# A change to a kernel

A Trainium2 kernel in Tile. Each change is traced through the code before it is run; then its result is given, and at the end why.

## The inputs

From the reference program:

~~~python
D_MODEL = 1024
BATCH = 1
SEQ = 512
DEPTH = 2
DA_HEADS = 4
DA_QK_DIM = 64
DA_V_DIM = 2 * DA_QK_DIM
RET_HEADS = 4
RET_QK_DIM = 64
RET_V_DIM = 64
RET_CHUNK = 128
SC_WIDTH = 256
SC_GROUPS = 4
CONV_W = 3
D_FF = 2816
REL_BUCKETS = 32
REL_MAX_DIST = 128
ROPE_THETA = 10000.0
Q_BLOCK = 128
EPS = 1e-6
N_BRANCH = 3
DA_QK_W = DA_HEADS * 2 * DA_QK_DIM
DA_V_W = DA_HEADS * DA_V_DIM
RET_QK_W = RET_HEADS * RET_QK_DIM
RET_V_W = RET_HEADS * RET_V_DIM
IN_SPLITS = (DA_QK_W, DA_QK_W, DA_V_W,
             RET_QK_W, RET_QK_W, RET_V_W, RET_V_W,
             SC_WIDTH, SC_WIDTH, SC_WIDTH,
             N_BRANCH * D_MODEL)
IN_WIDTH = 2 * DA_QK_W + DA_V_W + 2 * RET_QK_W + 2 * RET_V_W + 3 * SC_WIDTH + N_BRANCH * D_MODEL
kernel_name = "hybrid_gated_diffattn_retention_shortconv"
_drawn_inputs = setup_inputs
def setup_inputs(seed: int = 0) -> dict:
    key = jax.random.key(seed)
    ks = jax.random.split(key, 24)
    f32 = jnp.float32
    nrm = lambda k, shape, s: jax.random.normal(k, shape, f32) * s
    gain = lambda k, shape: 1.0 + 0.05 * jax.random.normal(k, shape, f32)
    return {
        "x": nrm(ks[0], (BATCH, SEQ, D_MODEL), 1.0),
        "rel_bias": nrm(ks[1], (REL_BUCKETS, DA_HEADS), 0.5),
        "norm_mix_g": gain(ks[2], (DEPTH, D_MODEL)),
        "w_in": nrm(ks[3], (DEPTH, D_MODEL, IN_WIDTH), D_MODEL ** -0.5),
        "b_gate": nrm(ks[4], (DEPTH, N_BRANCH * D_MODEL), 0.02),
        "da_q_norm_g": gain(ks[5], (DEPTH, DA_QK_DIM)),
        "da_k_norm_g": gain(ks[6], (DEPTH, DA_QK_DIM)),
        "da_lambda": nrm(ks[7], (DEPTH, 4, DA_QK_DIM), 0.1),
        "da_subln_g": gain(ks[8], (DEPTH, DA_V_DIM)),
        "ret_norm_g": gain(ks[9], (DEPTH, RET_V_DIM)),
        "sc_conv_w": nrm(ks[10], (DEPTH, CONV_W, SC_WIDTH), CONV_W ** -0.5),
        "sc_conv_b": nrm(ks[11], (DEPTH, SC_WIDTH), 0.02),
        "w_branch_da": nrm(ks[12], (DEPTH, DA_V_W, D_MODEL), DA_V_W ** -0.5),
        "w_branch_ret": nrm(ks[13], (DEPTH, RET_V_W, D_MODEL), RET_V_W ** -0.5),
        "w_branch_sc": nrm(ks[14], (DEPTH, SC_WIDTH, D_MODEL), SC_WIDTH ** -0.5),
        "w_out": nrm(ks[15], (DEPTH, D_MODEL, D_MODEL), 0.5 * D_MODEL ** -0.5),
        "norm_ffn_g": gain(ks[16], (DEPTH, D_MODEL)),
        "w_ffn_in": nrm(ks[17], (DEPTH, D_MODEL, 2 * D_FF), D_MODEL ** -0.5),
        "ffn_conv_w": nrm(ks[18], (DEPTH, CONV_W, D_FF), CONV_W ** -0.5),
        "ffn_conv_b": nrm(ks[19], (DEPTH, D_FF), 0.02),
        "w_ffn_out": nrm(ks[20], (DEPTH, D_FF, D_MODEL), 0.5 * D_FF ** -0.5),
    }
def setup_inputs(seed=0):
    import zlib
    import numpy as np
    out = dict(_drawn_inputs(seed))
    spreads = {}
    factors = {'b_gate': 8.0,
     'da_q_norm_g': 3.538,
     'da_k_norm_g': 3.935,
     'da_subln_g': 3.94,
     'ret_norm_g': 4.405,
     'sc_conv_b': 7.136,
     'ffn_conv_b': 7.273}
    for name, (base, spread) in spreads.items():
        noise = np.random.default_rng([zlib.crc32(name.encode()), seed]).standard_normal(out[name].shape)
        drawn = base * np.exp(spread * noise) if base else spread * noise
        out[name] = __import__('jax').numpy.asarray(drawn.astype(out[name].dtype))
    for name, factor in factors.items():
        out[name] = (out[name] * factor).astype(out[name].dtype)
    return out
~~~

## The kernel

This version passes the check below.

~~~python
import math
from contextlib import ExitStack
import numpy as np
import concourse.bass as bass
import concourse.tile as tile
from concourse import mybir
from concourse.masks import make_identity
from concourse._compat import with_exitstack
F32 = mybir.dt.float32
F32R = mybir.dt.float32r
I32 = mybir.dt.int32
AF = mybir.ActivationFunctionType
ALU = mybir.AluOpType
AX = mybir.AxisListType
PSUM = bass.MemoryType.PSUM
DRAM = bass.MemoryType.DRAM
P = 128
D = 1024
S = 512
DEPTH = 2
KT = D // P
ST = S // P
H = 4
DFF = 2816
FT = DFF // P
GROUPS = (8, 7, 7)
BUCKETS = 32
MAX_DIST = 128
EPS = 1e-6
BIG = 1.0e30
NTU = 30
STATS = 2
SOME = 5
COVER = 3.9
DONE = object()
HL = 3
G_MIX, G_FFN, B_GATE, G_Q, G_K, G_SUB, G_RET = 0, 8, 16, 40, 41, 42, 43
SC_W, SC_B, FF_W, FF_B, NPAR = 44, 50, 52, 118, 140
@with_exitstack
def trunk(ctx, tc, xT, wr, wh, wt, wda, wret, wsc, wo, wf, w2, par, lamp, relb, onehot, mask, rope, gtab, out):
    nc = tc.nc
    V, A, G, T = nc.vector, nc.scalar, nc.gpsimd, nc.tensor
    cp = ctx.enter_context(tc.tile_pool(name="cp", bufs=1))
    wp = ctx.enter_context(tc.tile_pool(name="wp", bufs=3))
    tp = ctx.enter_context(tc.tile_pool(name="tp", bufs=1))
    sp = ctx.enter_context(tc.tile_pool(name="sp", bufs=4))
    pm = ctx.enter_context(tc.tile_pool(name="pm", bufs=4, space=PSUM))
    pa = ctx.enter_context(tc.tile_pool(name="pa", bufs=4, space=PSUM))
    dr = ctx.enter_context(tc.tile_pool(name="dr", bufs=1, space=DRAM))
    def temp(name, w=S):
        return tp.tile([P, w], F32, tag="s", name=name, bufs=7, padded_shape=[P, S])
    def gslot(name):
        return tp.tile([P, S], F32, tag="g", name=name, bufs=10)
    def pairN(name):
        return tp.tile([P, 2, S], F32R, tag="N", name=name, bufs=10)
    def pairA(name, w=S):
        return tp.tile([P, 2, w], F32R, tag="aT", name=name, bufs=2, padded_shape=[P, 2, S])
    def wide(name, dt=F32R):
        return tp.tile([P, ST, 256], dt, tag="N", name=name, bufs=10)
    def run(steps):
        for _ in steps:
            pass
    def weave(first, second):
        due = 0.0
        for _ in first:
            due += COVER
            while due > 0.0:
                cost = next(second, None)
                if cost is None:
                    break
                due -= cost
        run(second)
    def staggered(tasks):
        t = 0
        while tasks:
            live = []
            for start, task in tasks:
                if start <= t and next(task, DONE) is DONE:
                    continue
                live.append((start, task))
            tasks = live
            t += 1
            yield
    def small(n, name):
        return sp.tile([P, n], F32, tag=f"s{n}", name=name, bufs=8)
    def main(name):
        return pm.tile([P, S], F32, tag="main", name=name)
    def aux(name):
        return pa.tile([P, S], F32, tag="aux", name=name)
    def weights(src, name):
        n = src.shape[1]
        with tc.high_priority():
            raw = wp.tile([P, n], F32, tag="raw", bufs=2, name="raw_" + name, padded_shape=[P, D])
            nc.sync.dma_start(raw, src)
            tag, bufs = ("", HL) if 2 * n > D else ("b", 2)
            hi, lo = [
                wp.tile([P, n], F32R, tag=t + tag, name=f"{t}_{name}", padded_shape=[P, D if n > D // 2 else D // 2], bufs=bufs)
                for t in ("hi", "lo")
            ]
            A.copy(hi, raw)
            V.tensor_tensor(lo, raw, hi.bitcast(F32), ALU.subtract)
        return hi, lo
    def mm3(o, a, b, start, stop):
        T.matmul(o, a[0], b[0], start=start, stop=False)
        T.matmul(o, a[0], b[1], start=False, stop=False)
        T.matmul(o, a[1], b[0], start=False, stop=stop)
    def split(src, hi, lo, g=None):
        if g is None:
            A.copy(hi, src)
            V.tensor_tensor(lo, src, hi.bitcast(F32), ALU.subtract)
        else:
            A.activation(hi, src, AF.Copy, scale=g)
            V.scalar_tensor_tensor(lo, src, g, hi.bitcast(F32), ALU.mult, ALU.subtract)
        return hi, lo
    def split2(src, t, g=None):
        n = src.shape[-1]
        return split(src, t[:, 0, :n], t[:, 1, :n], g)
    ident = cp.tile([P, P], F32, name="ident")
    make_identity(nc, ident)
    ones = cp.tile([P, P], F32, name="ones")
    G.memset(ones, 1.0)
    warm = cp.tile([P, 1], F32, name="warm")
    A.activation(warm, ones[:, 0:1], AF.Tanh)
    pars = []
    for l in range(DEPTH):
        p_ = cp.tile([P, NPAR], F32, name=f"par{l}")
        with tc.high_priority():
            nc.sync.dma_start(p_, par[l])
        pars.append(p_)
    x = [cp.tile([P, S], F32, name=f"x{k}") for k in range(KT)]
    def load_x(k):
        with tc.high_priority():
            nc.sync.dma_start(x[k], xT[:, k])
    rope_t = cp.tile([P, 2, ST, 64], F32, name="rope_t")
    gtab_t = cp.tile([P, ST, 8], F32, name="gtab_t")
    mask_t = cp.tile([P, P], F32, name="mask_t")
    bias_t = cp.tile([P, H, S], F32, name="bias_t")
    def constants():
        nc.sync.dma_start(gtab_t, gtab)
        nc.sync.dma_start(rope_t, rope)
        nc.sync.dma_start(mask_t, mask)
    def biases():
        rb = cp.tile([BUCKETS + 1, H], F32, name="rb")
        V.memset(rb[BUCKETS : BUCKETS + 1], -BIG)
        G.dma_start(rb[:BUCKETS], relb)
        line = dr.tile([H, 640], F32, name="line")
        for a, b in ((0, 512), (512, 640)):
            oh = temp(f"oh{a}", b - a)[: BUCKETS + 1]
            G.dma_start(oh, onehot[:, a:b])
            ps = aux(f"psb{a}")
            T.matmul(ps[:H, : b - a], rb, oh, start=True, stop=True)
            row = temp(f"line{a}", b - a)[:H]
            V.tensor_copy(row, ps[:H, : b - a])
            G.dma_start(line[:, a:b], row)
        skew = dr.tile([H, P * 640], F32, name="skew")
        G.dma_start(skew.rearrange("h (p n) -> h p n", n=640), line.unsqueeze(1).broadcast_to([H, P, 640]))
        src = skew[:, 127 : 127 + 639 * P].rearrange("h (p n) -> p h n", n=639)
        G.dma_start(bias_t, src[:, :, :S])
    pads = [cp.tile([P, S + 2], F32, name=f"pad{i}") for i in range(2)]
    for t in pads:
        G.memset(t[:, 0:2], 0.0)
    state = cp.tile([P, 2, ST - 1, P], F32R, name="state")
    G.memset(state.bitcast(F32), 0.0)
    qz = [cp.tile([P, ST, 2, P], F32R, name=f"qz{a}") for a in range(2)]
    for t in qz:
        G.memset(t.bitcast(F32), 0.0)
    def rsqrt(f, v, n, name):
        t = sp.tile([P, n], F32, tag=f"nt{n}", name=f"nt{name}", bufs=2)
        V.tensor_scalar(t.bitcast(I32), v.bitcast(I32), 1, None, ALU.logical_shift_right)
        V.tensor_scalar(f.bitcast(I32), t.bitcast(I32), -1.0, float(0x5F3759DF), ALU.mult, ALU.add)
        for _ in range(3):
            V.scalar_tensor_tensor(t, f, -0.5, f, ALU.mult, ALU.mult)
            V.tensor_tensor(t, t, v, ALU.mult)
            V.scalar_tensor_tensor(f, t, 1.5, f, ALU.add, ALU.mult)
    def split_x(l, which, name, k):
        hi = cp.tile([P, S], F32R, tag=f"xh{k}", name=f"xh{k}_{name}")
        lo = cp.tile([P, S], F32R, tag=f"xl{k}", name=f"xl{k}_{name}")
        return split(x[k], hi, lo, pars[l][:, which + k : which + k + 1])
    def norm_x(name):
        ss = temp(f"ss{name}")
        A.activation(ss, x[0], AF.Square)
        for k in range(1, KT):
            sq = temp(f"sq{k}{name}")
            A.activation(sq, x[k], AF.Square)
            V.tensor_tensor(ss, ss, sq, ALU.add)
        ps = aux(f"pss{name}")
        for st in range(ST):
            T.matmul(ps[:, st : st + 1], ss[:, st * P : (st + 1) * P], ones[:, 0:1], start=True, stop=True)
        ms = small(4, f"ms{name}")
        V.tensor_scalar(ms, ps[:, 0:4], 1.0 / D, EPS, ALU.mult, ALU.add)
        r = sp.tile([P, 4], F32, tag="r", name=f"r{name}", bufs=2)
        rsqrt(r, ms, 4, name)
        diag = temp(f"diag{name}")
        for st in range(ST):
            V.tensor_scalar(diag[:, st * P : (st + 1) * P], ident, r[:, st : st + 1], None, ALU.mult)
        pr = aux(f"pr{name}")
        T.matmul(pr, ones, diag, start=True, stop=True)
        rB = sp.tile([P, S], F32, tag="rB", name=f"rB{name}", bufs=1)
        A.copy(rB, pr)
        return r, rB
    def project(xg, ps, w):
        for k, xk in enumerate(xg):
            sl = slice(k * P, (k + 1) * P)
            mm3(ps, (w[0][:, sl], w[1][:, sl]), xk, k == 0, k == len(xg) - 1)
    def rms_cols(sq, n, scale, name):
        ms = small(n, f"ms{name}")
        V.tensor_reduce(ms, sq, AX.X, ALU.add)
        s = scale if isinstance(scale, float) else scale
        V.tensor_scalar(ms, ms, s, EPS, ALU.mult, ALU.add)
        f = small(n, f"f{name}")
        rsqrt(f, ms, n, name)
        return f
    def transposes(src, name):
        ps = aux(name)
        for st in range(ST):
            T.transpose(ps[:, st * P : (st + 1) * P], src(st), ident)
        return ps
    def conv(dst, padt, wcol, bcol):
        A.activation(dst, padt[:, 2 : S + 2], AF.Identity, bias=bcol, scale=wcol(2))
        V.scalar_tensor_tensor(dst, padt[:, 1 : S + 1], wcol(1), dst, ALU.mult, ALU.add)
        V.scalar_tensor_tensor(dst, padt[:, 0:S], wcol(0), dst, ALU.mult, ALU.add)
    def layer(l):
        pt = pars[l]
        L = f"L{l}"
        lam_init = 0.8 - 0.6 * math.exp(-0.3 * l)
        xg = []
        if l:
            xg = [split_x(l, G_MIX, f"m{L}", k) for k in range(KT)]
        def natural(src, w, name, evacuate):
            ps = [main(f"pn{name}{st}")[:, :w] for st in range(ST)]
            for u in range(4):
                new = range(len(xg), min(KT, (2, 4, KT, KT)[u]))
                for k in new:
                    load_x(k)
                hi, lo = weights(src[u], f"n{name}{u}")
                with tc.high_priority():
                    for k in new:
                        xg.append(split_x(l, G_MIX, f"m{L}", k))
                for st in range(ST):
                    cols = slice(st * P, (st + 1) * P)
                    for j in range(2):
                        k = 2 * u + j
                        sl = slice(j * w, (j + 1) * w)
                        mm3(
                            ps[st],
                            (xg[k][0][:, cols], xg[k][1][:, cols]),
                            (hi[:, sl], lo[:, sl]),
                            k == 0,
                            k == KT - 1,
                        )
                    if u == 3:
                        evacuate(st, ps[st])
                yield w / 100.0
        rr = []
        g8 = lambda t: t.rearrange("p (g d) -> p g d", d=64)
        def evacuate_rqk(st, ps):
            pre = temp(f"pre{st}{L}")
            V.tensor_tensor(g8(pre), g8(ps), rret[:, st].unsqueeze(2).broadcast_to([P, 8, 64]), ALU.mult)
            t = gslot(f"rr{st}{L}")
            tb = temp(f"tb{st}{L}")
            cs = rope_t[:, 0, st].unsqueeze(1).broadcast_to([P, 8, 64])
            sn = rope_t[:, 1, st].unsqueeze(1).broadcast_to([P, 8, 64])
            V.tensor_tensor(g8(t), g8(pre), cs, ALU.mult)
            V.tensor_tensor(g8(tb)[:, :, 0:32], g8(pre)[:, :, 32:64], sn[:, :, 0:32], ALU.mult)
            V.tensor_tensor(g8(tb)[:, :, 32:64], g8(pre)[:, :, 0:32], sn[:, :, 32:64], ALU.mult)
            V.tensor_tensor(t, t, tb, ALU.add)
            rr.append(t)
        first = natural(wr[l, 0], S, f"rqk{L}", evacuate_rqk)
        for _ in range(STATS):
            next(first)
        if not l:
            for _ in range(3 - STATS):
                next(first)
            constants()
        r, rB = norm_x(f"m{L}")
        r2 = small(4, f"r2{L}")
        V.tensor_tensor(r2, r, r, ALU.mult)
        V.tensor_scalar(r2, r2, 1.0 / 64, None, ALU.mult)
        rh = small(4, f"rh{L}")
        V.tensor_scalar(rh, r, 0.5, None, ALU.mult)
        rqk = sp.tile([P, ST, 2, 2], F32, tag="rqk", name=f"rqk{L}", bufs=2)
        rb_ = r.unsqueeze(2).broadcast_to([P, ST, 2])
        V.tensor_scalar(rqk[:, :, 0], rb_, -0.125, None, ALU.mult)
        V.tensor_scalar(rqk[:, :, 1], rb_, 1.0, None, ALU.mult)
        rret = sp.tile([P, ST, 8], F32, tag="rret", name=f"rret{L}", bufs=2)
        V.tensor_tensor(rret, gtab_t, r.unsqueeze(2).broadcast_to([P, ST, 8]), ALU.mult)
        run(first)
        if not l:
            biases()
        lpt = temp(f"lam{L}", 256).rearrange("p (a d) -> p a d", d=64)
        G.dma_start(lpt, lamp[l].partition_broadcast(P))
        lp = temp(f"lp{L}", 128).rearrange("p (a d) -> p a d", a=2)
        V.tensor_tensor(lp, lpt[:, 0::2], lpt[:, 1::2], ALU.mult)
        ls = small(2, f"ls{L}")
        V.tensor_reduce(ls, lp, AX.X, ALU.add)
        A.activation(ls, ls, AF.Exp)
        nlam = sp.tile([P, 1], F32, tag="nlam", name=f"nlam{L}", bufs=2)
        V.tensor_tensor(nlam, ls[:, 1:2], ls[:, 0:1], ALU.subtract)
        V.tensor_scalar(nlam, nlam, -lam_init, None, ALU.add)
        rv = [pairN(f"rv{b}{L}").rearrange("p a (s e) -> p a s e", s=2) for b in range(2)]
        sg = wide(f"sg{L}", F32)
        def evacuate_rvg(st, ps):
            A.activation(sg[:, st], ps[:, 256:512], AF.Tanh, scale=rh[:, st : st + 1])
            split(ps[:, 0:256], rv[st // 2][:, 0, st % 2], rv[st // 2][:, 1, st % 2], r[:, st : st + 1])
            V.scalar_tensor_tensor(sg[:, st], sg[:, st], 1.0, ps[:, 256:512], ALU.add, ALU.mult)
        run(natural(wr[l, 1], S, f"rvg{L}", evacuate_rvg))
        qkv = [None] * H
        def head_chunk(h):
            nat = wide(f"nat{h}{L}", F32)
            v = pairN(f"v{h}{L}")
            ms = small(16, f"msqk{h}{L}")
            def evacuate(st, ps):
                sl = slice(st * P, (st + 1) * P)
                A.copy(nat[:, st], ps[:, 0:256])
                A.activation(ps[:, 0:256], ps[:, 0:256], AF.Square)
                split(ps[:, 256:384], v[:, 0, sl], v[:, 1, sl], r[:, st : st + 1])
                V.tensor_reduce(ms[:, 4 * st : 4 * st + 4], g8(ps[:, 0:256]), AX.X, ALU.add)
            qkv[h] = nat, v
            yield from natural(wh[l, h], 384, f"h{h}{L}", evacuate)
            m4 = ms.rearrange("p (s g) -> p s g", g=4)
            V.tensor_tensor(m4, m4, r2.unsqueeze(2).broadcast_to([P, ST, 4]), ALU.mult)
            V.tensor_scalar(ms, ms, EPS, None, ALU.add)
            f = small(16, f"fqk{h}{L}")
            rsqrt(f, ms, 16, f"qk{h}{L}")
            yield 0.5
            V.tensor_tensor(f, f, rqk.rearrange("p s a b -> p (s a b)"), ALU.mult)
            n4 = nat.rearrange("p s (g d) -> p (s g) d", d=64)
            V.tensor_tensor(n4, n4, f.unsqueeze(2).broadcast_to([P, 16, 64]), ALU.mult)
        om = [None] * KT
        def attention(h):
            while not ready[h]:
                next(rest)
            nat, v = qkv[h]
            qk = []
            for n, gc in ((0, G_Q), (1, G_K)):
                ps = transposes(lambda st: nat[:, st, n * P : (n + 1) * P], f"pt{n}{h}{L}")
                qk.append(split2(ps, pairN(f"qk{n}{h}{L}"), pt[:, gc : gc + 1]))
            q, k = qk
            yield
            yield
            o = sp.tile([P, S], F32, tag="o", name=f"o{h}{L}", bufs=2)
            zs = sp.tile([P, 4], F32, tag="zs", name=f"zs{h}{L}", bufs=2)
            ms = sp.tile([P, 4], F32, tag="mso", name=f"mso{h}{L}", bufs=2)
            st_ = [{} for _ in range(ST)]
            def scores(i):
                W = (i + 1) * P
                nm = f"{h}{i}{L}"
                qs = slice(i * P, (i + 1) * P)
                z = small(2, f"z{nm}")
                e = []
                for m in range(2):
                    rows = slice(m * 64, (m + 1) * 64)
                    pS = aux(f"pS{m}{nm}")
                    mm3(pS[:, :W], (q[0][rows, qs], q[1][rows, qs]), (k[0][rows, :W], k[1][rows, :W]), True, True)
                    s_ = temp(f"s{m}{nm}", W)
                    mn = small(1, f"mn{m}{nm}")
                    V.tensor_tensor_reduce(s_, pS[:, :W], bias_t[:, h, S - W : S], 1.0, 3.0e38, ALU.add, ALU.min, mn)
                    A.activation(s_, s_, AF.Exp, bias=mn, scale=-1.0, accum_out=z[:, m : m + 1])
                    e.append(s_)
                st_[i].update(z=z, e=e)
            def combine(i):
                z, e = st_[i]["z"], st_[i]["e"]
                c = small(2, f"c{h}{i}{L}")
                V.reciprocal(c, z)
                V.tensor_copy(zs[:, i : i + 1], c[:, 0:1])
                V.scalar_tensor_tensor(c[:, 1:2], c[:, 1:2], nlam, z[:, 0:1], ALU.mult, ALU.mult)
                V.scalar_tensor_tensor(e[0], e[1], c[:, 1:2], e[0], ALU.mult, ALU.add)
            def turn(i):
                W = (i + 1) * P
                e = st_[i]["e"]
                pT = aux(f"pT{h}{i}{L}")
                for J in range(i + 1):
                    T.transpose(pT[:, J * P : (J + 1) * P], e[0][:, J * P : (J + 1) * P], ident)
                st_[i]["a"] = split2(pT[:, :W], pairA(f"aT{h}{i}{L}"))
            def values(i):
                if i % 2 == 0:
                    st_[0]["po"] = aux(f"po{i}{h}{L}").rearrange("p (i a e) -> p i a e", i=2, a=2)
                oi = st_[0]["po"][:, i % 2]
                ah, al = st_[i]["a"]
                qs = slice(i * P, (i + 1) * P)
                for J in range(i + 1):
                    js = slice(J * P, (J + 1) * P)
                    T.matmul(oi, ah[:, js], v[:, :, js], start=J == 0, stop=False)
                    T.matmul(oi[:, 0], al[:, js], v[:, 0, js], start=False, stop=J == i)
                A.copy(o[:, qs], oi[:, 0])
                V.tensor_tensor(o[:, qs], o[:, qs], oi[:, 1], ALU.add)
                A.activation(oi[:, 0], o[:, qs], AF.Square, scale=zs[:, i : i + 1], accum_out=ms[:, i : i + 1])
            for t in range(ST + 1):
                if t < ST:
                    scores(t)
                if t:
                    turn(t - 1)
                yield
                if t < ST:
                    combine(t)
                if t:
                    values(t - 1)
                yield
            V.tensor_scalar(ms, ms, 1.0 / P, EPS, ALU.mult, ALU.add)
            f = small(4, f"fo{h}{L}")
            rsqrt(f, ms, 4, f"o{h}{L}")
            V.scalar_tensor_tensor(f, f, 1.0 - lam_init, zs, ALU.mult, ALU.mult)
            V.tensor_tensor(
                o.rearrange("p (g d) -> p g d", d=P),
                o.rearrange("p (g d) -> p g d", d=P),
                f.unsqueeze(2).broadcast_to([P, 4, P]),
                ALU.mult,
            )
            yield
            yield
            ps = transposes(lambda st: o[:, st * P : (st + 1) * P], f"pto{h}{L}")
            om[h] = split2(ps, pairN(f"om{h}{L}"), pt[:, G_SUB : G_SUB + 1])
            yield
        kn = (wide(f"knh{L}"), wide(f"knl{L}"))
        def retention(p):
            if p == 0:
                for st in range(ST):
                    split(rr[st][:, 256:512], kn[0][:, st], kn[1][:, st])
            rT = []
            for c in (p, 2 + p):
                ps = transposes(lambda st: rr[st][:, c * P : (c + 1) * P], f"ptr{c}{L}")
                rT.append(split2(ps, pairN(f"rT{c}{L}")))
            rq, rk = rT
            for hh in range(2):
                b = slice(hh * 64, (hh + 1) * 64)
                A.copy(qz[0][b, :, hh], rq[0][b].bitcast(F32).rearrange("p (n i) -> p n i", n=ST))
                V.tensor_copy(qz[1][b, :, hh], rq[1][b].bitcast(F32).rearrange("p (n i) -> p n i", n=ST))
            yield
            yield
            es = slice(p * P, (p + 1) * P)
            pR = aux(f"pR{p}{L}")
            for m in range(ST - 1):
                kv = (kn[0][:, m, es], kn[1][:, m, es]), (rv[m // 2][:, 0, m % 2, es], rv[m // 2][:, 1, m % 2, es])
                mm3(pR[:, m * P : (m + 1) * P], *kv, True, True)
            R = temp(f"R{p}{L}", 3 * P)
            A.copy(R, pR[:, : 3 * P])
            V.tensor_tensor(R[:, P : 2 * P], R[:, P : 2 * P], R[:, 0:P], ALU.add)
            V.tensor_tensor(R[:, 2 * P : 3 * P], R[:, 2 * P : 3 * P], R[:, P : 2 * P], ALU.add)
            R3 = R.rearrange("p (n e) -> p n e", e=P)
            for hh in range(2):
                b = slice(hh * 64, (hh + 1) * 64)
                split(R3[b, :, b], state[b, 0, :, b], state[b, 1, :, b])
            o = temp(f"onr{p}{L}")
            ov = o.rearrange("p (n h d) -> p n h d", n=ST, h=2)
            PT = [None, None]
            def scores(b):
                pS = aux(f"pS{p}{b}{L}")
                for n in (2 * b, 2 * b + 1):
                    ns = slice(n * P, (n + 1) * P)
                    mm3(pS[:, n % 2 * 256 : n % 2 * 256 + 256], (rk[0][:, ns], rk[1][:, ns]), (qz[0][:, n], qz[1][:, n]), True, True)
                d_ = temp(f"rd{p}{b}{L}")
                V.tensor_tensor(
                    d_.rearrange("p (n i) -> p n i", n=ST),
                    pS.rearrange("p (n i) -> p n i", n=ST),
                    mask_t.unsqueeze(1).broadcast_to([P, ST, P]),
                    ALU.mult,
                )
                PT[b] = split2(d_, pairA(f"PT{p}{b}{L}"))
            def values(b):
                po = aux(f"por{p}{b}{L}").rearrange("p (n h a e) -> p n h a e", n=2, h=2, a=2)
                for n in (2 * b, 2 * b + 1):
                    ns = slice(n * P, (n + 1) * P)
                    on = po[:, n % 2]
                    for hh in range(2):
                        hs = slice((2 * p + hh) * 64, (2 * p + hh + 1) * 64)
                        cols = slice((n % 2 * 2 + hh) * P, (n % 2 * 2 + hh + 1) * P)
                        T.matmul(on[:, hh], PT[b][0][:, cols], rv[b][:, :, n % 2, hs], start=hh == 0, stop=False)
                        T.matmul(on[:, hh, 0], PT[b][1][:, cols], rv[b][:, 0, n % 2, hs], start=False, stop=n == 0 and hh == 1)
                    if n:
                        mm3(on[:, :, 0], (rq[0][:, ns], rq[1][:, ns]), (state[:, 0, n - 1], state[:, 1, n - 1]), False, True)
                oh = ov[:, 2 * b : 2 * b + 2]
                A.copy(oh, po[:, :, :, 0])
                V.tensor_tensor(oh, oh, po[:, :, :, 1], ALU.add)
            scores(0)
            yield
            scores(1)
            yield
            values(0)
            yield
            values(1)
            o8 = o.rearrange("p (g d) -> p g d", d=64)
            sq = temp(f"sqr{p}{L}")
            sqv = sq.rearrange("p (g d) -> p g d", d=64)
            A.activation(sqv, o8, AF.Square)
            f = rms_cols(sqv, 8, 1.0 / 64, f"r{p}{L}")
            yield
            fv = f.rearrange("p (n a) -> p n a", a=2)
            V.tensor_tensor(fv, fv, rh.unsqueeze(2).broadcast_to([P, ST, 2]), ALU.mult)
            V.tensor_tensor(o8, o8, f.unsqueeze(2).broadcast_to([P, 8, 64]), ALU.mult)
            onv = o.rearrange("p (n e) -> p n e", n=ST)
            V.tensor_tensor(onv, onv, sg[:, :, es], ALU.mult)
            yield
            yield
            ps = transposes(lambda st: o[:, st * P : (st + 1) * P], f"ptor{p}{L}")
            om[4 + p] = split2(ps, pairN(f"omr{p}{L}"), pt[:, G_RET : G_RET + 1])
            yield
        def proj_T(u, name):
            w = weights(wt[l, u], f"t{L}{u}")
            ps = main(f"pt{name}")
            project(xg, ps, w)
            return ps
        def shortconv(j):
            ev = []
            for b in (1, 2, 0):
                if ev:
                    yield 5.2
                e = gslot(f"sc{b}{j}{L}")
                V.tensor_tensor(e, proj_T(2 * b + j, f"sc{b}{j}{L}"), rB, ALU.mult)
                ev.append(e)
            padt = pads[j]
            V.tensor_tensor(padt[:, 2 : S + 2], ev[0], ev[1], ALU.mult)
            y = gslot(f"scy{j}{L}")
            wc = SC_W + 3 * j
            conv(y, padt, lambda t: pt[:, wc + t : wc + t + 1], pt[:, SC_B + j : SC_B + j + 1])
            V.tensor_tensor(y, y, ev[2], ALU.mult)
            om[6 + j] = split2(y, pairN(f"oms{j}{L}"))
            yield 5.2
        bh = sp.tile([P, 24], F32, tag="bh", name=f"bh{L}", bufs=1)
        V.tensor_scalar(bh, pt[:, B_GATE : B_GATE + 24], 0.5, None, ALU.mult)
        def gate(b, d):
            j = b * KT + d
            t = gslot(f"gt{j}{L}")
            V.tensor_tensor(t, proj_T(6 + j, f"g{j}{L}"), rB, ALU.mult)
            A.activation(t, t, AF.Tanh, bias=bh[:, j : j + 1], scale=0.5)
            return t
        def branch(t, d, b, w, ks, mats):
            ps = main(f"pb{d}{b}{L}")
            for n, k in enumerate(ks):
                sl = slice(k * P, (k + 1) * P)
                mm3(ps, (w[0][:, sl], w[1][:, sl]), mats[n], n == 0, n == len(ks) - 1)
            V.scalar_tensor_tensor(t, t, 1.0, ps, ALU.add, ALU.mult)
        acc = [None] * KT
        def side(b, src, mats):
            for d in range(KT):
                t = gate(b, d)
                yield 5.2
                if d % 2 == 0:
                    w = weights(src[l, d // 2], f"b{b}{L}{d}")
                branch(t, d, b, w, range(2 * (d % 2), 2 * (d % 2) + 2), mats())
                if acc[d] is None:
                    acc[d] = t
                else:
                    V.tensor_tensor(acc[d], acc[d], t, ALU.add)
                yield 1.3
        ready = [False] * H
        def filler():
            side2 = side(2, wsc, lambda: om[6:8])
            def some(n):
                for _ in range(n):
                    yield next(side2)
            between = (shortconv(0), shortconv(1), some(SOME))
            for h in range(H):
                yield from head_chunk(h)
                ready[h] = True
                if h < H - 1:
                    yield from between[h]
            yield from side2
            yield from side(1, wret, lambda: om[4:6])
        rest = filler()
        weave(staggered([(4 * p, retention(p)) for p in range(2)] + [(6 + 8 * h, attention(h)) for h in range(H)]), rest)
        y = []
        for d in range(KT):
            t = gate(0, d)
            branch(t, d, 0, weights(wda[l, d], f"bd{L}{d}"), range(4), om[0:4])
            V.tensor_tensor(t, acc[d], t, ALU.add)
            y.append(split2(t, pairN(f"y{d}{L}")))
        for e in range(KT):
            w = weights(wo[l, e], f"o{L}{e}")
            ps = main(f"po{e}{L}")
            project(y, ps, w)
            V.scalar_tensor_tensor(x[e], ps, 0.5, x[e], ALU.mult, ALU.add)
        xg = [split_x(l, G_FFN, f"f{L}", k) for k in range(KT)]
        rB = None
        f0 = 0
        for grp, width in enumerate(GROUPS):
            act = []
            for fi in range(width):
                f = f0 + fi
                ps = main(f"pg{f}{L}")
                project(xg, ps, weights(wf[l, 2 * f], f"fg{L}{f}"))
                if rB is None:
                    _, rB = norm_x(f"f{L}")
                padt = pads[f % 2]
                V.tensor_tensor(padt[:, 2 : S + 2], ps, rB, ALU.mult)
                c = temp(f"c{f}{L}")
                wc = FF_W + 3 * f
                conv(c, padt, lambda t: pt[:, wc + t : wc + t + 1], pt[:, FF_B + f : FF_B + f + 1])
                th = temp(f"fth{f}{L}")
                A.activation(th, c, AF.Tanh, scale=0.5)
                V.scalar_tensor_tensor(c, th, 1.0, c, ALU.add, ALU.mult)
                ps = main(f"pu{f}{L}")
                project(xg, ps, weights(wf[l, 2 * f + 1], f"fu{L}{f}"))
                u = temp(f"u{f}{L}")
                V.tensor_tensor(u, ps, rB, ALU.mult)
                V.tensor_tensor(u, u, c, ALU.mult)
                at = pairN(f"act{f}{L}")
                act.append(split2(u, at))
            for d in range(KT):
                w = weights(w2[l, d, :, f0 * P : (f0 + width) * P], f"w2{L}{grp}{d}")
                ps = main(f"p2{grp}{d}{L}")
                project(act, ps, w)
                V.scalar_tensor_tensor(x[d], ps, 0.5, x[d], ALU.mult, ALU.add)
                if l == DEPTH - 1 and grp == len(GROUPS) - 1:
                    nc.sync.dma_start(out[:, d], x[d])
            f0 += width
    for l in range(DEPTH):
        layer(l)
def _consts():
    f = np.float32
    onehot = np.zeros((BUCKETS + 1, 640), f)
    half = BUCKETS // 2
    for n in range(640):
        dist = 511 - n
        if dist < 0:
            onehot[BUCKETS, n] = -1.0
            continue
        b = dist
        if dist >= half:
            b = half + int(math.log(dist / half) / math.log(MAX_DIST / half) * (BUCKETS - half))
            b = min(b, BUCKETS - 1)
        onehot[b, n] = -1.0
    inv = (f(10000.0) ** (-np.arange(32, dtype=f) / f(32))).astype(f)
    ang = (np.arange(S, dtype=f)[:, None] * inv[None, :]).astype(f).astype(np.float64)
    cs, sn = np.cos(ang), np.sin(ang)
    table = np.stack([np.concatenate([cs, cs], 1), np.concatenate([-sn, sn], 1)], 0).astype(f)
    rope = np.ascontiguousarray(table.reshape(2, ST, P, 64).transpose(2, 0, 1, 3))
    mask = (np.arange(P)[None, :] >= np.arange(P)[:, None]).astype(f)
    pos = np.arange(S, dtype=np.float64)
    gtab = np.zeros((P, ST, 4, 2), f)
    for c in range(4):
        for b in range(2):
            g = np.float64(np.log1p(-(2.0 ** (-5.0 - (2 * (c % 2) + b)))))
            col = np.exp(g * pos) if c < 2 else np.exp(-g * pos) / 8.0
            gtab[:, :, c, b] = col.reshape(ST, P).T
    return onehot, mask, rope, gtab.reshape(P, ST, 8)
def _layout(i):
    C = np.ascontiguousarray
    def cols(w, n):
        L, kk, _ = w.shape
        return C(w.reshape(L, kk // P, P, n, P).transpose(0, 3, 2, 1, 4)).reshape(L, n, P, kk)
    w_in = i["w_in"]
    nat = np.concatenate([w_in[:, :, o + h * P : o + (h + 1) * P] for h in range(H) for o in (0, 512, 1024)], 2)
    def rows(w, n, width):
        return C(w.reshape(DEPTH, 4, 2, P, n, width).transpose(0, 4, 1, 3, 2, 5)).reshape(DEPTH, n, 4, P, 2 * width)
    def two(w):
        return C(cols(w, KT).reshape(DEPTH, 4, 2, P, 256).transpose(0, 1, 3, 2, 4)).reshape(DEPTH, 4, P, 512)
    a = {}
    a["xT"] = C(i["x"][0].T.reshape(KT, P, S).transpose(1, 0, 2))
    a["wr"] = rows(w_in[:, :, 1536:2560], 2, S)
    a["wh"] = rows(nat, H, 384)
    a["wt"] = cols(w_in[:, :, 2560:], NTU)
    a["wda"] = cols(i["w_branch_da"], KT)
    a["wret"] = two(i["w_branch_ret"])
    a["wsc"] = two(i["w_branch_sc"])
    a["wo"] = cols(i["w_out"], KT)
    wf = i["w_ffn_in"].reshape(DEPTH, KT, P, 2, FT, P).transpose(0, 4, 3, 2, 1, 5)
    a["wf"] = C(wf).reshape(DEPTH, 2 * FT, P, KT * P)
    a["w2"] = cols(i["w_ffn_out"], KT)
    par = np.zeros((DEPTH, P, NPAR), np.float32)
    par[:, :, G_MIX : G_MIX + 8] = i["norm_mix_g"].reshape(DEPTH, KT, P).transpose(0, 2, 1)
    par[:, :, G_FFN : G_FFN + 8] = i["norm_ffn_g"].reshape(DEPTH, KT, P).transpose(0, 2, 1)
    par[:, :, B_GATE : B_GATE + 24] = i["b_gate"].reshape(DEPTH, 24, P).transpose(0, 2, 1)
    par[:, :, G_Q] = np.concatenate([i["da_q_norm_g"]] * 2, 1)
    par[:, :, G_K] = np.concatenate([i["da_k_norm_g"]] * 2, 1)
    par[:, :, G_SUB] = i["da_subln_g"]
    par[:, :, G_RET] = np.concatenate([i["ret_norm_g"]] * 2, 1)
    par[:, :, SC_W : SC_W + 6] = i["sc_conv_w"].reshape(DEPTH, 3, 2, P).transpose(0, 3, 2, 1).reshape(DEPTH, P, 6)
    par[:, :, SC_B : SC_B + 2] = i["sc_conv_b"].reshape(DEPTH, 2, P).transpose(0, 2, 1)
    par[:, :, FF_W : FF_W + 66] = i["ffn_conv_w"].reshape(DEPTH, 3, FT, P).transpose(0, 3, 2, 1).reshape(DEPTH, P, 66)
    par[:, :, FF_B : FF_B + 22] = i["ffn_conv_b"].reshape(DEPTH, FT, P).transpose(0, 2, 1)
    a["par"] = par
    a["lamp"] = C(i["da_lambda"])
    a["relb"] = C(i["rel_bias"])
    a["onehot"], a["mask"], a["rope"], a["gtab"] = _consts()
    return a
_ORDER = ["xT", "wr", "wh", "wt", "wda", "wret", "wsc", "wo", "wf", "w2", "par", "lamp", "relb", "onehot", "mask", "rope", "gtab"]
def kernel(**inputs):
    import concourse.bacc as _bacc
    from concourse.bass_utils import run_bass_kernel_spmd as _run
    arrays = _layout({k: np.asarray(v) for k, v in inputs.items()})
    nc = _bacc.Bacc("TRN2", target_bir_lowering=False, num_devices=1)
    maps, args = {}, []
    for name in _ORDER:
        a = arrays[name]
        maps[f"in_{name}"] = a
        args.append(nc.dram_tensor(f"in_{name}", a.shape, mybir.dt.from_np(a.dtype), kind="ExternalInput").ap())
    args.append(nc.dram_tensor("out_0", (P, KT, S), F32, kind="ExternalOutput").ap())
    with tile.TileContext(nc, schedule_with_timeline_sim=True) as tc:
        trunk(tc, *args)
    r = _run(nc, [maps], core_ids=[0])
    got = r.results[0]["out_0"]
    return np.ascontiguousarray(got.transpose(1, 0, 2).reshape(D, S).T)[None]
~~~

## The check

Each version is built for the chip and then run in the instruction-level simulator with its race detector on. The run must end, and the outputs must be finite and agree with the reference within bounds. A version can fail by a data race, a semaphore race, a deadlock, NaN or inf, wrong values, a read of memory that it has not written, or a refusal by the build. The simulator fills memory that was never written with NaN and refuses most reads of bytes that still belong to an earlier tile. Tile gives a tile its slot at its first write; tiles of one tag take their slots in the order in which the code first writes them, while other ready work may be reordered; a deadlock over slots is found when the kernel is built.

## Change 1, to the kernel above

~~~diff
--- before.py
+++ after.py
@@ -30,6 +30,8 @@
 BIG = 1.0e30
 NTU = 30
 STATS = 2
+WARM = 11
+SINGLE = 1
 SOME = 5
 COVER = 3.9
 DONE = object()
@@ -48,9 +50,9 @@
     pa = ctx.enter_context(tc.tile_pool(name="pa", bufs=4, space=PSUM))
     dr = ctx.enter_context(tc.tile_pool(name="dr", bufs=1, space=DRAM))
     def temp(name, w=S):
-        return tp.tile([P, w], F32, tag="s", name=name, bufs=7, padded_shape=[P, S])
+        return tp.tile([P, w], F32, tag="s", name=name, bufs=6, padded_shape=[P, S])
     def gslot(name):
-        return tp.tile([P, S], F32, tag="g", name=name, bufs=10)
+        return tp.tile([P, S], F32, tag="g", name=name, bufs=9)
     def pairN(name):
         return tp.tile([P, 2, S], F32R, tag="N", name=name, bufs=10)
     def pairA(name, w=S):
@@ -87,19 +89,30 @@
         return pm.tile([P, S], F32, tag="main", name=name)
     def aux(name):
         return pa.tile([P, S], F32, tag="aux", name=name)
-    def weights(src, name):
+    starting = [True]
+    def ordered(i):
+        if starting[0]:
+            tc.keep_in_program_order(i)
+        return i
+    def load_w(src, name):
         n = src.shape[1]
         with tc.high_priority():
             raw = wp.tile([P, n], F32, tag="raw", bufs=2, name="raw_" + name, padded_shape=[P, D])
-            nc.sync.dma_start(raw, src)
+            ordered(nc.sync.dma_start(raw, src))
+        return raw
+    def split_w(raw, name):
+        n = raw.shape[1]
+        with tc.high_priority():
             tag, bufs = ("", HL) if 2 * n > D else ("b", 2)
             hi, lo = [
                 wp.tile([P, n], F32R, tag=t + tag, name=f"{t}_{name}", padded_shape=[P, D if n > D // 2 else D // 2], bufs=bufs)
                 for t in ("hi", "lo")
             ]
-            A.copy(hi, raw)
-            V.tensor_tensor(lo, raw, hi.bitcast(F32), ALU.subtract)
+            (A.copy(hi, raw))
+            (V.tensor_tensor(lo, raw, hi.bitcast(F32), ALU.subtract))
         return hi, lo
+    def weights(src, name):
+        return split_w(load_w(src, name), name)
     def mm3(o, a, b, start, stop):
         T.matmul(o, a[0], b[0], start=start, stop=False)
         T.matmul(o, a[0], b[1], start=False, stop=False)
@@ -109,8 +122,8 @@
             A.copy(hi, src)
             V.tensor_tensor(lo, src, hi.bitcast(F32), ALU.subtract)
         else:
-            A.activation(hi, src, AF.Copy, scale=g)
-            V.scalar_tensor_tensor(lo, src, g, hi.bitcast(F32), ALU.mult, ALU.subtract)
+            (A.activation(hi, src, AF.Copy, scale=g))
+            (V.scalar_tensor_tensor(lo, src, g, hi.bitcast(F32), ALU.mult, ALU.subtract))
         return hi, lo
     def split2(src, t, g=None):
         n = src.shape[-1]
@@ -121,21 +134,23 @@
     G.memset(ones, 1.0)
     warm = cp.tile([P, 1], F32, name="warm")
     A.activation(warm, ones[:, 0:1], AF.Tanh)
-    pars = []
-    for l in range(DEPTH):
-        p_ = cp.tile([P, NPAR], F32, name=f"par{l}")
-        with tc.high_priority():
-            nc.sync.dma_start(p_, par[l])
-        pars.append(p_)
+    ps = pa.tile([P, S], F32, tag="aux", name="ps_warm")
+    for _ in range(WARM):
+        T.matmul(ps[:, :P], ones, ones, start=True, stop=True)
+    pars = [cp.tile([P, NPAR], F32, name=f"par{l}") for l in range(DEPTH)]
+    with tc.high_priority():
+        ordered(nc.sync.dma_start(pars[0], par[0]))
     x = [cp.tile([P, S], F32, name=f"x{k}") for k in range(KT)]
     def load_x(k):
         with tc.high_priority():
-            nc.sync.dma_start(x[k], xT[:, k])
+            ordered(nc.sync.dma_start(x[k], xT[:, k]))
     rope_t = cp.tile([P, 2, ST, 64], F32, name="rope_t")
     gtab_t = cp.tile([P, ST, 8], F32, name="gtab_t")
     mask_t = cp.tile([P, P], F32, name="mask_t")
     bias_t = cp.tile([P, H, S], F32, name="bias_t")
     def constants():
+        for l in range(1, DEPTH):
+            nc.sync.dma_start(pars[l], par[l])
         nc.sync.dma_start(gtab_t, gtab)
         nc.sync.dma_start(rope_t, rope)
         nc.sync.dma_start(mask_t, mask)
@@ -229,27 +244,31 @@
         def natural(src, w, name, evacuate):
             ps = [main(f"pn{name}{st}")[:, :w] for st in range(ST)]
             for u in range(4):
-                new = range(len(xg), min(KT, (2, 4, KT, KT)[u]))
-                for k in new:
-                    load_x(k)
-                hi, lo = weights(src[u], f"n{name}{u}")
-                with tc.high_priority():
+                for ks in (((2 * u,), (2 * u + 1,)) if u < SINGLE and len(xg) < KT else ((2 * u, 2 * u + 1),)):
+                    new = range(len(xg), max(len(xg), KT if ks[-1] == 5 else ks[-1] + 1))
                     for k in new:
-                        xg.append(split_x(l, G_MIX, f"m{L}", k))
-                for st in range(ST):
-                    cols = slice(st * P, (st + 1) * P)
-                    for j in range(2):
-                        k = 2 * u + j
-                        sl = slice(j * w, (j + 1) * w)
-                        mm3(
-                            ps[st],
-                            (xg[k][0][:, cols], xg[k][1][:, cols]),
-                            (hi[:, sl], lo[:, sl]),
-                            k == 0,
-                            k == KT - 1,
-                        )
-                    if u == 3:
-                        evacuate(st, ps[st])
+                        load_x(k)
+                    cols = slice((ks[0] % 2) * w, (ks[-1] % 2 + 1) * w)
+                    raw = load_w(src[u, :, cols], f"n{name}{ks[0]}")
+                    with tc.high_priority():
+                        for k in new:
+                            xg.append(split_x(l, G_MIX, f"m{L}", k))
+                    hi, lo = split_w(raw, f"n{name}{ks[0]}")
+                    if len(xg) == KT:
+                        starting[0] = False
+                    for st in range(ST):
+                        cols = slice(st * P, (st + 1) * P)
+                        for j, k in enumerate(ks):
+                            sl = slice(j * w, (j + 1) * w)
+                            mm3(
+                                ps[st],
+                                (xg[k][0][:, cols], xg[k][1][:, cols]),
+                                (hi[:, sl], lo[:, sl]),
+                                k == 0,
+                                k == KT - 1,
+                            )
+                        if ks[-1] == KT - 1:
+                            evacuate(st, ps[st])
                 yield w / 100.0
         rr = []
         g8 = lambda t: t.rearrange("p (g d) -> p g d", d=64)
@@ -331,11 +350,21 @@
             while not ready[h]:
                 next(rest)
             nat, v = qkv[h]
-            qk = []
-            for n, gc in ((0, G_Q), (1, G_K)):
-                ps = transposes(lambda st: nat[:, st, n * P : (n + 1) * P], f"pt{n}{h}{L}")
-                qk.append(split2(ps, pairN(f"qk{n}{h}{L}"), pt[:, gc : gc + 1]))
-            q, k = qk
+            halves = slice(0, 64), slice(64, P)
+            gq, gk = pt[:, G_Q : G_Q + 1], pt[:, G_K : G_K + 1]
+            qs2, kh2 = pairN(f"q{h}{L}"), pairN(f"k{h}{L}")
+            kl = tp.tile([P, S], F32R, tag="kl", name=f"kl{h}{L}", bufs=2)
+            ps = transposes(lambda st: nat[:, st, 0:P], f"pt0{h}{L}")
+            for m in range(2):
+                a, b = halves[m], halves[1 - m]
+                A.activation(qs2[a, m], ps[a], AF.Copy, scale=gq[a])
+                V.scalar_tensor_tensor(qs2[b, m], ps[a], gq[a], qs2[a, m].bitcast(F32), ALU.mult, ALU.subtract)
+            ps = transposes(lambda st: nat[:, st, P : 2 * P], f"pt1{h}{L}")
+            for m in range(2):
+                a, b = halves[m], halves[1 - m]
+                A.activation(kh2[a, m], ps[a], AF.Copy, scale=gk[a])
+                A.activation(kh2[b, m], ps[a], AF.Copy, scale=gk[a])
+                V.scalar_tensor_tensor(kl[a], ps[a], gk[a], kh2[a, m].bitcast(F32), ALU.mult, ALU.subtract)
             yield
             yield
             o = sp.tile([P, S], F32, tag="o", name=f"o{h}{L}", bufs=2)
@@ -348,10 +377,12 @@
                 qs = slice(i * P, (i + 1) * P)
                 z = small(2, f"z{nm}")
                 e = []
+                pS2 = [aux(f"pS{m}{nm}") for m in range(2)]
                 for m in range(2):
-                    rows = slice(m * 64, (m + 1) * 64)
-                    pS = aux(f"pS{m}{nm}")
-                    mm3(pS[:, :W], (q[0][rows, qs], q[1][rows, qs]), (k[0][rows, :W], k[1][rows, :W]), True, True)
+                    T.matmul(pS2[m][:, :W], qs2[:, m, qs], kh2[:, m, :W], start=True, stop=False)
+                for m in range(2):
+                    T.matmul(pS2[m][:, :W], qs2[halves[m], m, qs], kl[halves[m], :W], start=False, stop=True)
+                for m, pS in enumerate(pS2):
                     s_ = temp(f"s{m}{nm}", W)
                     mn = small(1, f"mn{m}{nm}")
                     V.tensor_tensor_reduce(s_, pS[:, :W], bias_t[:, h, S - W : S], 1.0, 3.0e38, ALU.add, ALU.min, mn)
~~~

### Trace

**Step 1. The diff in order.**
- Constants `WARM = 11`, `SINGLE = 1`.
- Tag "s" goes from 7 to 6 slots, tag "g" from 10 to 9.
- `weights` becomes `load_w` (raw and DMA) plus `split_w` (hi/lo). `ordered` calls `tc.keep_in_program_order` while `starting[0]` holds.
- `split` only gains parentheses.
- Eleven warm matmuls write one "aux" tile. `pars[1]` is now loaded in `constants()`.
- `natural` loops over groups `ks`. The first u can be two single-k pieces.
- `attention` builds `qs2`, `kh2` (tag "N") and `kl` (new tag, 2 slots).
- `scores` issues four matmuls into two "aux" tiles.

**Step 2. Space.** `kl` is [128,512] of 4 bytes: 2048 bytes times 2 slots, so +4096 per partition. Tag "s" gives back 2048 and tag "g" 2048. The sum is zero, and PSUM pools keep 4 + 4 banks.

**Step 3. Does "s" still fit in 6?** In `scores(t)`, `e[0]` and `e[1]` become live. `turn(t-1)` comes after it, so `e[0]` of t-1 is live too: 3 per head. Heads start 8 ticks apart. Head h runs `scores(3)` on its call 8, while head h+1 runs only its first transposes. On h's call 10, `turn(3)` precedes `scores(0)` of h+1, so peaks do not add.

Retention 0 holds `o` from tick 4 to 8, retention 1 from tick 8 to 12. At tick 6: `onr0`, `R1`, `rd`. At tick 9: `onr1`, `sqr1` and two score tiles, which is 4. At tick 10: `onr1` and 3 score tiles. The norm holds `ss`, `sq` or `diag`; the FFN holds `c`, `th`, `u`. Nothing in code order reaches 7, so no cycle arises here.

**Step 4. Does "g" still fit in 9?** `rr` holds 4 until retention 1 transposes at tick 4. Shortconv uses three `ev` plus `y`: at most 8 even if `rr` were still live. `some(SOME)` takes five yields of `side2`: gates 0, 1, 2, three tiles, and comes after both shortconvs. After `side2` finishes, `acc` holds 8.

`side(1, ...)` makes one `t` per d: 8 + 1 = 9. `V.tensor_tensor(acc[d], acc[d], t, ALU.add)` frees it before the next gate's first write. In the last loop, d=0 has 8 `acc` plus `t` = 9; the add frees `acc[0]`, and `split2` frees `t`. The peak equals the count exactly, and each release depends only on earlier instructions.

**Step 5. `natural` at l=0, first trips.**
- u=0, `len(xg)`=0: groups (0,) and (1,). For (0,): `new` = range(0,1), `cols` = 0:512, and raw is n=512. `2 * n > D` is 1024 > 1024, false, so tags "hib"/"lob" padded to 512. `sl` with j=0 is 0:512 and k=0 starts the group.
- For (1,): `new` = range(1,2), `cols` = 512:1024, again j=0. This is the right half of the row for k=1.
- u=1: ks=(2,3), `new` = 2,3, `cols` = 0:1024.
- u=2: ks=(4,5), the `ks[-1] == 5` arm gives `new` = 4..7, and `starting[0]` turns false.
- u=3: ks=(6,7), `new` = range(8,8), empty; stop at k=7 and `evacuate` runs.

The yield stays one per u. Three `next(first)` calls precede `norm_x`, so all eight `x` are loaded by then. For l=1 `len(xg)` is 8: only pairs, `new` always empty. The loads match the old (2, 4, KT, KT).

**Step 6. Can fixed DMA order block?** Queue: par0, x0, raw0, x1, raw1, x2, x3, raw of u=1, x4..x7, raw of u=2. The third raw waits for a slot of 2, freed by the split of raw0. That split needs raw0 and a "b" slot (two pieces, two slots), all earlier in the queue. The u=2 raw likewise needs only the split of raw1. No edge points forward. What `keep_in_program_order` does inside is not printed; its calls cover only these DMAs.

**Step 7. Who writes `pars[1]`?** `constants()` runs when `not l`, with `range(1, DEPTH)` = 1. Layer 1 reads it later in code, so a tracked dependency exists. `pars[0]` is loaded before the first `split_x`.

**Step 8. Warm matmuls.** `ones` is fully memset earlier. The 128 columns of one bank are overwritten with start each time and never read; the slot is released after the last writer. The later user of that bank starts with `first_mm`, so stale bits are cleared.

**Step 9. The q and k operands.** For m=0: a = 0:64, b = 64:128. `qs2[a,0]` gets q-hi of rows 0-63. `qs2[b,0]` is `ps[a]*gq[a] - qs2[a,0]`, q-lo of the same rows, on partitions 64-127. For m=1 the halves swap. All four quarters of `qs2` are written. `kh2[a,m]` and `kh2[b,m]` both hold k-hi of rows a; `kl[a]` is the k-lo, both halves written.

Is an output on other partitions legal? The inputs `ps[a]`, `gq[a]` and `qs2[a, m]` share a start partition, so the mismatched-SBUF-inputs hazard that the Trainium skill's VectorE page describes is absent. That page's hold model tracks output start quadrant separately from input start quadrant, which fits an output elsewhere. Starts are 0 and 64. Only one tensor input is in PSUM.

**Step 10. Is the product unchanged?** The first matmul has K=128: q-hi·k-hi + q-lo·k-hi. The second, on `halves[m]`, is q-hi·k-lo. That is the same three terms as `mm3`. Stationary is 128 columns, moving is W = 128 to 512, output [128, W] within one bank.

**Step 11. PSUM groups.** Order: start bank A, start bank B, finish A (rows 0-63), finish B (rows 64-127). Each group has its own bank, so no `first_mm` clears the other's bits. Do row tiles collide? The Trainium skill's PSUM page forbids different row tiles in one bank at the same time. The two K=64 tiles go to different banks. In each bank the other writer occupies all rows, which include the K=64 tile's rows, so those two cannot be concurrent row tiles.

**Step 12. "aux" slots.** With `po` held between values(even) and values(odd), `scores` adds two: 3 live. At h's call 10 `po`, then `pT` (released by its split), then the next head's two: at most 4. Fits.

**Step 13. "N" and "kl".** Two "N" tiles before, two now, the same lifetimes through `scores(3)`. `kl` of head h+1 is written at call 8 of head h: two slots, and head h+2 comes 8 ticks later, after the last read of h.

**Step 14. Weighing.** No fault followed from any step. The riskiest new access is the partition-shifted `qs2[b, m]`; its full coverage is closed by `a, b = halves[m], halves[1 - m]` over both m. A tight count is tag "g" at 9 of 9, closed by the add into `acc[d]`. The forecast is that the version should pass.

Verdict before the run: it passes the check (chance of passing: 88 in 100).

### Result

The version passed the check.

## Why change 1 passed

A near version read memory that it had not written, or went out of bounds:

~~~text
RuntimeError: Attempt to read data for sbuf tensor x6_102 (id: 17) accessed memory that's uninitialized
~~~

From that version to this one (the hunks that bear on the fault; 6 others are left out):

~~~diff
--- before.py
+++ after.py
@@ -246,5 +246,5 @@
             for u in range(4):
                 for ks in (((2 * u,), (2 * u + 1,)) if u < SINGLE and len(xg) < KT else ((2 * u, 2 * u + 1),)):
-                    new = range(len(xg), max(len(xg), ks[-1] + 1))
+                    new = range(len(xg), max(len(xg), KT if ks[-1] == 5 else ks[-1] + 1))
                     for k in new:
                         load_x(k)
~~~

At layer 0, `norm_x` squares all eight tiles `x[0]` to `x[7]`. It runs after `STATS` = 2 calls of `next(first)` and `3 - STATS` = 1 more, so after u = 0, 1, 2 of `natural`. Every `load_x` must therefore stand in those three trips.

In this version u=0 loads x0 and x1, u=1 loads x2 and x3, and u=2 has `ks` = (4, 5). There `KT if ks[-1] == 5 else ks[-1] + 1` gives `range(4, 8)`, so x4 to x7 are loaded.

The near version had `max(len(xg), ks[-1] + 1)`. Its u=2 loads only x4 and x5, and x6 and x7 come with u=3, which is drawn by `run(first)` after `norm_x`. The message names `x6_102`, the first tile left unloaded. The reading instruction is not named; it is likely the `AF.Square` in `norm_x`. The value of `SINGLE` does not alter this, since u=2 covers k = 4 and 5 whether as a pair or as two single pieces.

The rule comes from the code and the message: a tile must be written, in code order, before the first instruction that reads it. The kernel before the change met it through `(2, 4, KT, KT)[u]`.

The trace in hindsight. The forecast was right. Step 5 decides it: it walks `range(4, 8)` at u=2, counts three `next(first)` calls before `norm_x` and concludes that all eight tiles are loaded. Step 14 ranks `qs2[b, m]` as the riskiest access, whereas the near version broke on the loads. Step 6 rests on the unprinted inside of `keep_in_program_order`; the pass settles that the build finds no deadlock. Step 9 infers from a hold model that an output may start on other partitions; the pass shows that the build and the simulator accept it, while a chip run is not run. The 9 of 9 count for tag "g" in step 4 holds when recounted.

To carry over. When loads are moved into the trips of a Python generator, count how many `next` calls precede the first consumer of all the tiles, and check that every load falls inside those trips.
